# A change to a kernel

A Trainium2 kernel in raw Bass. Each change is traced through the code before it is run; then its result is given, and at the end why.

## The inputs

From the reference program:

~~~python
D_MODEL = 1024
BATCH = 1
SEQ = 256
DEPTH = 2
EPS = 1e-6
M_HEADS = 4
M_DH = D_MODEL // 8
M_W = M_HEADS * M_DH
M_CHUNK = 128
CONV_K = 4
B_HEADS = 8
B_DH = D_MODEL // 16
B_W = B_HEADS * B_DH
MOBA_BLOCK = 256
MOBA_TOPK = 3
MOBA_QCHUNK = 64
C_HEADS = 8
C_DH = D_MODEL // 16
C_VDH = 2 * C_DH
C_W = C_HEADS * C_VDH
C_QBLOCK = 128
PEER_HEADS = 8
PEER_NKEYS = 128
PEER_N = PEER_NKEYS * PEER_NKEYS
PEER_DK = 256
PEER_TOPK = 16
PEER_TOK_CHUNK = 128
IN_EVEN = 4 * M_W + 2 * M_HEADS + 3 * B_W
MIX_EVEN = M_W + B_W
IN_ODD = 4 * C_HEADS * C_DH + C_HEADS * C_VDH
N_EVEN = (DEPTH + 1) // 2
N_ODD = DEPTH // 2
DEPTH_2 = 1
HEAD_DIM = 64
MEM_LEN = 256
GRID_W = 64
NA_HEADS = D_MODEL // (2 * HEAD_DIM)
NA_WIN_ROWS = 8
NA_WIN_COLS = 16
DIL_PAIRS = ((128, 1), (512, 4), (2048, 16))
DIL_GROUPS = len(DIL_PAIRS)
DIL_HEADS_PER_GROUP = D_MODEL // (4 * HEAD_DIM)
DIL_HEADS = DIL_GROUPS * DIL_HEADS_PER_GROUP
DIL_BLOCK = 128
MEM_HEADS = 4
T5_BUCKETS = 32
T5_MAX_DIST = 1024
def setup_inputs(seed=0):
    out = dict(first_inputs(seed))
    for name, value in second_inputs(seed + 1).items():
        if name != "x":
            out[name + "_2"] = value
    return out
def setup_inputs(seed=0):
    import zlib
    import numpy as np
    out = dict(_drawn_inputs(seed))
    spreads = {}
    factors = {'norm_mix_g': 2.987,
     'ev_igate_b': 8.0,
     'ev_mnorm_g': 2.896,
     'ev_qn_g': 3.937,
     'ev_kn_g': 5.23,
     'od_qn_g': 4.071,
     'od_kn_g': 3.066,
     'g_mix_2': 2.908,
     'qk_gain_2': 3.791,
     't5_table_2': 3.173,
     'g_mem_2': 8.0,
     'b_r1_2': 50.44,
     'b_r2_2': 27.112,
     'od_onorm_g': 3.363,
     'na_rpb_2': 5.596,
     'g_ffn_2': 8.0}
    for name, (base, spread) in spreads.items():
        noise = np.random.default_rng([zlib.crc32(name.encode()), seed]).standard_normal(out[name].shape)
        drawn = base * np.exp(spread * noise) if base else spread * noise
        out[name] = jnp.asarray(drawn.astype(out[name].dtype))
    for name, factor in factors.items():
        out[name] = (out[name] * factor).astype(out[name].dtype)
    return out
~~~

## The kernel

This version passes the check below. Parts that the changes do not touch are left out, as marked.

~~~python
import math
from contextlib import ExitStack
import numpy as np
import concourse.bass as bass
from concourse import mybir
F32 = mybir.dt.float32
U32 = mybir.dt.uint32
ALU = mybir.AluOpType
ACT = mybir.ActivationFunctionType
AX = mybir.AxisListType
P = 128
HALF = P // 2
D = 1024
S = 256
T = S // P
KT = D // P
EPS = 1e-6
NEG = -1e30
RING = 4
CH = 512
M_HEADS, M_DH = 4, 128
B_HEADS, C_HEADS, NA_HEADS, MEM_HEADS = 8, 8, 8, 4
DIL_GROUPS, DIL_HPG = 3, 4
DIL_PAIRS = ((128, 1), (512, 4), (2048, 16))
GRID_W, NA_KR, NA_KC = 64, 15, 31
T5_BUCKETS, T5_MAX_DIST = 32, 1024
LAM_INIT = 0.8 - 0.6 * math.exp(-0.3)
PEER_H, NKEYS, TOPK = 8, 128, 16
PEER_N = NKEYS * NKEYS
SLOTS = PEER_H * TOPK
UNITS = T * PEER_H
PICKS = 2 * UNITS * TOPK
ROWS = 8
DIAGS = 8
IN1, OUT1, WQ1 = 12, 4, 8
PARTS = IN1 + OUT1 + WQ1
N_EXP, N_GRP, PER_GRP = 32, 4, 8
ROW_HOMES = (0, 1, 2, 3, 4, 5, 6, 7)
MOE_RING = 6
AHEAD = 8
QUAD = 4
QUADS = N_EXP // QUAD
CAP = P // QUAD
FULL = CAP
PIECES = 12
C_ID, C_DIST, C_MASKT, C_NAM, C_BLK, C_IOTA = 0, 128, 512, 768, 832, 960
C_SEL = C_IOTA + P
C_N = C_SEL + 1
C_COND, C_GAIN, C_MIX1, C_CONV, C_GATE, C_GATEB, C_ROUTE = (C_N + o for o in (0, 8, 18, 26, 58, 122, 124))
C_ALL = C_ROUTE + 288
VECS = 20
MIX_VECS = (12, 13, 14, 15)
MIX_ORDER = ((0, 0), (1, 0), (0, 1), (1, 1), (2, 0), (3, 0), (2, 1), (3, 1))
VEC_PARTS = ((0, 0), (0, 2), (2, 3), (3, 5), (5, 6), (6, 8), (8, 10), (10, 12))
G_EVQ, G_EVK, G_ODQ, G_ODK, G_NAQ, G_NAK, G_DLQ, G_DLK, G_MMQ, G_MMK = range(10)
TW = 2 * S - 1
RW = 2 * GRID_W - 1
NDR = 7
def slope(h):
    return 2.0 ** (-8.0 * (h + 1) / 8)
def shape_constants():
    c = np.zeros((P, C_N), np.float32)
    p = np.arange(P)[:, None]
    c[:, C_ID:C_ID + P] = np.eye(P)
    dist = p + P - np.arange(3 * P)[None]
    c[:, C_DIST:C_DIST + 3 * P] = np.where(dist >= 0, dist, -NEG)
    c[:, C_MASKT:C_MASKT + S] = np.where(p <= np.arange(S)[None], 0, NEG)
    qc = p % GRID_W
    first = np.clip(qc - 8, 0, GRID_W - 16)
    kc = np.arange(GRID_W)[None]
    c[:, C_NAM:C_NAM + GRID_W] = np.where((kc >= first) & (kc < first + 16), 0, NEG)
    c[:, C_BLK:C_BLK + P] = (p // 64) == (np.arange(P)[None] // 64)
    c[:, C_IOTA:C_IOTA + P] = np.arange(P)[None]
    c[:, C_SEL:C_SEL + 1] = p % 32 == 0
    rel = np.arange(TW) - (S - 1)
    nb = T5_BUCKETS // 2
    exact = nb // 2
    n = np.abs(rel)
    nf = np.maximum(n, 1).astype(np.float32)
    large = exact + (np.log(nf / np.float32(exact)) / np.float32(math.log(T5_MAX_DIST / exact))
                     * np.float32(nb - exact)).astype(np.int32)
    bucket = (rel > 0) * nb + np.where(n < exact, n, np.minimum(large, nb - 1))
    onehot = np.zeros((T5_BUCKETS, TW), np.float32)
    onehot[bucket, np.arange(TW)] = 1
    dmask = np.zeros((DIL_HPG, DIL_GROUPS, TW), np.float32)
    for g, (win, dil) in enumerate(DIL_PAIRS):
        dmask[:, g] = np.where((rel % dil == 0) & (n <= win // 2), 0, NEG)
    return c, onehot, dmask
def weight_stream():
# ... lines 90 to 92 left out
    for n in (2, 3, 0, 1):
        slots.append(("ada", view("ada_w", 0, n * CH), [("part", n), ("quarters", n)]))
    vecs = [("vec", view("ada_w", l, n * CH), [("sum" if l == 0 or n >= 10 else "row", l, n)])
# ... lines 96 to 122 left out
    rows("out0", ("ev_w_out", 0), CH, ("y", CH))
    vec(4)
    for n in range(4):
        slots.append(("wq0", view("peer_wq", 0, n * CH), [("tile0", 0, 4 * n)]))
# ... lines 127 to 132 left out
    for n in range(2):
        rows("out2", ("w_out_2", 0), n * CH, ("y", n * CH))
# ... lines 135 to 160 left out
def last_segments(v):
# ... lines 162 to 168 left out
    for h in range(NA_HEADS):
        bias = [na_bias[:, h, (2 - 2 * t) * GRID_W:(2 - 2 * t) * GRID_W + S] for t in range(T)]
        home = (flat_y, flat_h)[h // 4][:, h % 4 * CH:(h % 4 + 1) * CH]
        seg(h, 0, 4, h, bias, (zn, 64 * h), home, 0, [stat[:, 2 * h + t:2 * h + t + 1] for t in range(T)])
    wide = [spare[:, 0:3 * CH], spare[:, 3 * CH:6 * CH], flat_y[:, 0:3 * CH], flat_h[:, 0:3 * CH]]
    for pair in range(2):
        for g in range(DIL_GROUPS):
            for h in (2 * pair, 2 * pair + 1):
# ... lines 177 to 179 left out
                seg(NA_HEADS + h, 8, 14, i, bias, (zn, 512 + 64 * i), wide[h][:, g * CH:(g + 1) * CH], free,
                    [stat[:, 16 + 6 * h + 3 * t + g:17 + 6 * h + 3 * t + g] for t in range(T)], g == 0, g == DIL_GROUPS - 1)
    for h in range(MEM_HEADS):
        home = (flat_y[:, 3 * CH:4 * CH], flat_h[:, 3 * CH:4 * CH], work[:, 0:CH], work[:, CH:2 * CH])[h]
# ... lines 184 to 186 left out
def program(nc, a, out):
    ctx = ExitStack()
    with ctx:
# ... lines 190 to 194 left out
        x = sb("x", [P, T, D])
        h = sb("h", [P, T, D])
        y_g2 = sb("y_g2", [P, 4 * D])
        y = y_g2[:, 0:T * D].rearrange("p (t n) -> p t n", t=T)
        g2 = y_g2[:, T * D:4 * D].rearrange("p (l n) -> p l n", l=2)
        hT = sb("hT", [P, KT, S])
        mod = sb("mod", [P, 5 * D])
        arena = sb("arena", [P, 32768])
        ring = arena[:, 0:RING * KT * CH].rearrange("p (r n) -> p r n", r=RING)
# ... lines 204 to 206 left out
        gvec = sb("gvec", [P, D])
        cst = sb("cst", [P, C_ALL])
        ada_b = sb("ada_b", [24, CH])
# ... lines 210 to 215 left out
        ada_rows = sb("ada_rows", [P, 3, CH])
# ... lines 217 to 229 left out
        mix_part = [flat_h[:, CH:2 * CH], flat_h[:, 3 * CH:4 * CH]]
        ada_part = [work[:, 0:CH], work[:, CH:2 * CH]]
# ... lines 232 to 239 left out
        rowbuf = [arena[:, 2048 * b:2048 * (b + 1)] for b in ROW_HOMES]
# ... lines 241 to 265 left out
        op = ctx.enter_context(nc.psum_tensor("summed", [P, 2, 512], F32))
# ... lines 267 to 333 left out
        row_in = [sem(f"row_in{i}") for i in range(ROWS)]
# ... lines 335 to 412 left out
        place, before, use, taken, held = [], [], [], {}, [0] * RING
# ... lines 414 to 423 left out
        for m, n in enumerate(phase_slots["in0"]):
            in_order += [n] + vec_slots[slice(*VEC_PARTS[m])]
# ... lines 426 to 452 left out
        def rows_left(r):
            return PICKS - ROWS + max(ROW_HOMES.index(2 * r), ROW_HOMES.index(2 * r + 1)) + 1
        NLOADS = 3
        THIRD = 3 * SLOTS
        def landed(n):
            return 16 * (n // ROWS + 1)
# ... lines 459 to 464 left out
        flat_y = y_g2[:, 0:T * D]
# ... lines 466 to 471 left out
        causal_home = [work[:, CH * j:CH * (j + 1)] for j in range(4)] + [tk[:, CH * j:CH * (j + 1)] for j in range(3)] + [work[:, 0:CH]]
        last_segs, wide = last_segments(views)
        B0, U0 = len(att["moba"][1]), len(att["moba"][0])
        turned_last = [tk[:, 4608:5120], tk[:, 5120:5632], work[:, 2 * CH:3 * CH], work[:, 3 * CH:4 * CH]]
        den_last = stat[:, 64:96]
        CONVS = 6
        weighed_w = [flat_y[:, CH * (i - 18):CH * (i - 17)] if i >= 18 else flat_h[:, CH * ((i + (i >= 16) * 2) % 4):CH * ((i + (i >= 16) * 2) % 4 + 1)]
                     for i in range(VECS)]
        turned_p = [y[:, t, CH:2 * CH] for t in range(T)]
# ... lines 481 to 509 left out
        diag = tk[:, 2816:3840].rearrange("p (d n) -> p d n", d=DIAGS)
# ... lines 511 to 548 left out
        t5_tab = flat_y[0:T5_BUCKETS, 3 * CH:3 * CH + 12]
# ... lines 550 to 554 left out
        route = zbuf[:, 6400:6400 + 256]
        route_u = zbuf[:, 6656:6688].bitcast(U32)
        hot0 = zbuf[:, 6688:6704].rearrange("p (t n) -> p t n", t=T)
        hot1 = zbuf[:, 6704:6720].rearrange("p (t n) -> p t n", t=T)
        picked_in = zbuf[:, 6720:6784].rearrange("p (t n) -> p t n", t=T)
        w_in = zbuf[:, 7064:7128].rearrange("p (t n) -> p t n", t=T)
        picked = zbuf[:, 6800:6864].rearrange("p (t n) -> p t n", t=T)
        rank = zbuf[:, 6864:6928].rearrange("p (t n) -> p t n", t=T)
        w_over = zbuf[:, 6928:6992].rearrange("p (t n) -> p t n", t=T)
        below = zbuf[:, 6992:7056].rearrange("p (t n) -> p t n", t=T)
        over = zbuf[:, 7056:7058]
        flag = zbuf[:, 7058:7059].bitcast(U32)
        all_ones = gvec[:, 0:P]
        earlier = gvec[:, P:2 * P]
        xe = mod[:, 0:1024].rearrange("p (k n) -> p k n", k=KT)
        eout = mod[:, 1024:2048]
        selT = mod[:, 2048:2304].rearrange("p (t n) -> p t n", t=T)
        sel = mod[:, 2304:2560].rearrange("p (t n) -> p t n", t=T)
        selg = mod[:, 2560:2816].rearrange("p (t n) -> p t n", t=T)
        hid = mod[:, 2816:3328].rearrange("p (f n) -> p f n", f=4)
        hid_rows = mod[:, 3328:3840]
        block = ctx.enter_context(nc.Block())
        def piece_bank(n, t):
            return (tp, op)[n % 2][:, t, n // 2 * S:(n // 2 + 1) * S]
        w_e = [a["w1_2"][0], a["w3_2"][0], a["w2_2"][0]]
        def spill_view(s, j):
            return moe_slot[s].rearrange("p (k c) -> p k c", k=KT if j < 2 else 4)
        def spill_src(j, e):
            v = w_e[j].rearrange("e (k p) n -> p e k n", p=P)
            if isinstance(e, int):
                return v[:, e, :, :]
            return v[:, bass.ds(e, 1), :, :].rearrange("p o k n -> p (o k) n")
        def piece_place(q, n):
            if isinstance(q, int) and q == 0 and n < AHEAD:
                return n
            return (n + PIECES - AHEAD) % MOE_RING
        def piece_landed(q, n):
            if isinstance(q, int) and q == 0 and n < AHEAD:
                return 16
            if piece_place(q, n) < 4:
                return q * 32 + (32 if n >= AHEAD else 16)
            return q * 32 + (16 if n >= MOE_RING else 0)
        def piece_src(q, n):
            if isinstance(q, int):
                return a["moe_pieces"][q, n]
            return a["moe_pieces"][bass.ds(q, 1), n, :, :].rearrange("o p n -> p (o n)")
        @block.sync
        def _(sync):
            sync.dma_start(cst[:], a["cst"]).then_inc(loaded, 16)
            sync.dma_start(ada_b[:], a["ada_b"].rearrange("l (n c) -> (l n) c", n=12)).then_inc(loaded, 16)
            sync.dma_start(x[:], a["x"][0].rearrange("(t p) n -> p t n", p=P)).then_inc(loaded, 16)
            def load_weights(n):
                if before[n] is not None:
                    slot_free(sync, before[n])
                sync.dma_start(ring[:, place[n], :], a["w_slots"][n]).then_inc(w_landed[place[n]], 16)
            for n in range(phase_slots["in2"][0]):
                load_weights(n)
            sync.wait_ge(h_ready, T)
            sync.wait_ge(y_ready, 1)
            for q in range(q_of(T, 2)):
                if q == WQ1:
                    sync.wait_ge(sub_done, 4 + PEER_H)
                    sync.dma_start(keys, a["peer_keys"][1].rearrange("c n d -> n c d")).then_inc(loaded, 16)
                if q >= 2:
                    sync.wait_ge(d_mm, q - 1)
                p = q if q < WQ1 else WQ1 + (q - WQ1) % PARTS if q < q_of(T, 0) else WQ1 + PARTS + q - q_of(T, 0)
                sync.dma_start(ring1[q % 2], a["w_parts"][p]).then_inc(w1_in[q % 2], 16)
            sync.wait_ge(x_ready, T + 5)
            for t in range(T):
                sync.dma_start(mem_rows[t], a["mem_2"][0][t * P:(t + 1) * P, :]).then_inc(loaded, 16)
            for i in range(len(IN2_PARTS)):
                q = q_of(T, 2 + i)
                sync.wait_ge(d_mm, q - 1)
                sync.dma_start(ring2[q % 2], a["w_parts"][WQ1 + PARTS + 2 + i]).then_inc(w1_in[q % 2], 16)
            for n in range(phase_slots["in2"][0], phase_slots["in2"][0] + RING):
                sync.wait_ge(vsum, rows_left(place[n]))
                sync.dma_start(ring[:, place[n], :], a["w_slots"][n]).then_inc(w_landed[place[n]], 16)
            for n in range(phase_slots["in2"][0] + RING, len(slots)):
                load_weights(n)
            def first_piece(n):
                sync.dma_start(moe_slot[n], piece_src(0, n)).then_inc(p_in[n], 16)
            def next_piece(q, n):
                r = piece_place(q, n)
                sync.dma_start(moe_slot[r], piece_src(q, n)).then_inc(p_in[r], 16)
            for n in range(2):
                held = len(slots) - RING + n
                sync.wait_ge(gemm_done, group_end(held))
                first_piece(n)
            sync.wait_ge(y_ready, 2)
            for n in range(RING, MOE_RING + 1):
                first_piece(n)
            sync.wait_ge(gemm_done, g_n)
            for n in range(2, RING):
                first_piece(n)
            sync.wait_ge(x_ready, 5 * T + 1)
            first_piece(MOE_RING + 1)
            for n in range(AHEAD, PIECES):
                sync.wait_ge(p_used, n - AHEAD + 1)
                next_piece(0, n)
            for n in range(PIECES):
                sync.wait_ge(p_used, PIECES + n - (AHEAD if n < AHEAD - MOE_RING else MOE_RING) + 1)
                next_piece(1, n)
            with sync.Fori(2, QUADS) as q:
                for n in range(PIECES):
                    sync.wait_ge(p_used, q * PIECES + (n - MOE_RING + 1))
                    next_piece(q, n)
            for n in range(4):
                sync.wait_ge(scat_read, 4 * (QUADS - 1) + 2 * n + 2)
                sync.dma_start(out[0][:, n * S:(n + 1) * S].rearrange("(t p) n -> p t n", p=P),
                               x[:, :, n * S:(n + 1) * S]).then_inc(out_done, 16)
            sync.wait_ge(flag_ready, 1)
            with sync.If(sync.value_load(flag[0:1, 0:1], min_val=0, max_val=2 * S) > 0):
                sync.wait_ge(p_used, PIECES * QUADS)
                for s in range(MOE_RING):
                    e, j = divmod(s, 3)
                    sync.dma_start(spill_view(s, j), spill_src(j, e)).then_inc(p_in[s], 16)
                with sync.Fori(1, N_EXP // 2) as i:
                    for s in range(MOE_RING):
                        e, j = divmod(s, 3)
                        if j < 2:
                            sync.wait_ge(e_up, i * 8 + (4 * e + 2 * j + 2 - 8))
                        else:
                            sync.wait_ge(e_down, i * 8 + (4 * e + 4 - 8))
                        sync.dma_start(spill_view(s, j), spill_src(j, i * 2 + e)).then_inc(p_in[s], 16)
                sync.wait_ge(x_ready, 6 * T + 1)
                sync.wait_ge(out_done, 16 * 2 * T)
                sync.dma_start(out[0].rearrange("(t p) n -> p t n", p=P), x[:]).then_inc(out_done, 16)
                sync.wait_ge(out_done, 16 * (2 * T + 1))
            sync.wait_ge(out_done, 16 * 2 * T)
        @block.gpsimd
        def _(pool):
            own = [0]
            def link(ins):
                own[0] += 1
                ins.then_inc(pool_own, 1)
                pool.wait_ge(pool_own, own[0])
            def load_gain(n, src):
                if n >= 1:
                    pool.wait_ge(gvec_used, T * n)
                row = bass.AP(tensor=src.tensor, offset=src.offset, ap=[[0, P], [1, D]])
                pool.dma_start(gvec[:], row).then_inc(gvec_in, 16)
            def gate_and_square():
                pool.wait_ge(sig_done, 1)
                pool.wait_ge(lam_in, 48)
                pool.tensor_tensor(mo_sig, mo_sig, mnorm.unsqueeze(1).to_broadcast([P, T, CH]), ALU.mult).then_inc(sig_done, 1)
                pool.wait_ge(mm_read, M_HEADS)
                for t in range(T):
                    pool.tensor_tensor(h[:, t, 0:CH], y[:, t, 0:CH], y[:, t, 0:CH], ALU.mult).then_inc(hn_sq, 1)
# ... lines 703 to 746 left out
            for n in range(PICKS):
                b = n % ROWS
# ... lines 749 to 756 left out
                if n >= ROWS:
                    pool.wait_ge(vsum, n - ROWS + 1)
# ... lines 759 to 761 left out
                pool.indirect_dma_start(rowbuf[b], None, a["peer_uv"].rearrange("l n d -> (l n) d"),
                                        bass.IndirectOffsetOnAxis(ap=idx[:, col(n):col(n) + 1], axis=0)).then_inc(row_in[b], 16)
# ... lines 764 to 776 left out
        def _(pe):
            def project(name, part=slice(None), tile=None):
# ... lines 779 to 943 left out
            def last_projection():
                steps = [((), ()), ((0, 1), ()), ((2, 3), ()), ((4, 5), ()), ((6, 7), (0, 1)), ((8, 9), (2, 3))]
                for m, (sums, spreads) in enumerate(steps):
                    project("in2", slice(m, m + 1))
# ... lines 948 to 1059 left out
            def mix(i):
                if i < len(MIX_ORDER):
                    k, j = MIX_ORDER[i]
                    project("mix", slice(k, k + 1), tile=j)
# ... lines 1064 to 1071 left out
                pe.wait_ge(gates_g, 1)
                pe.wait_ge(em_ready, 1)
                for c, row in enumerate((G_, EM_)):
                    for t in range(T):
                        mm = pe.transpose(tp[:, 0, 4 * (2 * c + t):4 * (2 * c + t) + 4], row[:, t * P:(t + 1) * P], ident[0:4, 0:4])
                mm.then_inc(gates_t, 1)
            def mlstm():
                pe.wait_ge(silu_done, 8)
                pe.wait_ge(gates_c, 1)
                def scores(hh):
                    if hh >= 2:
                        pe.wait_ge(mm_p, hh - 1)
                        pe.wait_ge(mm_arg, hh - 1)
                    q, k = zt(hh), zt(4 + hh)
                    pe.matmul(tp[:, hh % 2, 0:S], ident[0:4, hh:hh + 1].to_broadcast([4, P]), NM_,
                              start=True, stop=True).then_inc(mm_b, 1)
                    pe.matmul(sp_[:, hh % 2, 0:S], k[:, 0:P], q, start=True, stop=True)
                    pe.matmul(sp_[:, hh % 2, S:S + P], k[:, P:S], q[:, P:S], start=True, stop=True).then_inc(mm_s, 1)
                mix(0)
                scores(0)
                for hh in range(M_HEADS):
                    if hh + 1 < M_HEADS:
                        scores(hh + 1)
                        mix(2 * hh + 1)
                    else:
                        pe.wait_ge(mm_arg, M_HEADS)
                        head_spread("moba", 0)
                        head_spread("moba", 1)
                    pe.wait_ge(mm_p, hh + 1)
                    if hh == 1:
                        pe.wait_ge(qk_root, 1)
                    if hh >= 2:
                        pe.wait_ge(mm_read, hh - 1)
                    pt = ml_p[:, hh % 2, :]
                    o = op[:, hh % 2, :]
                    for rhs, c0, w in ((None, 0, P), (ones1, S, 1)):
                        for t in range(T):
                            for u in range(t + 1):
                                r = ones1[:, 0:1] if rhs is not None else zn[:, u, P * hh:P * (hh + 1)]
                                mm = pe.matmul(o[:, c0 + t * w:c0 + (t + 1) * w], pt[:, (t + u) * P:(t + u + 1) * P], r,
                                               start=u == 0, stop=u == t)
                    mm.then_inc(mm_o, 1)
                    if hh < 2:
                        mix(2 * hh + 2)
            def turn_keys(l):
                if l == 0:
                    pe.wait_ge(keys_in, 16)
                else:
                    pe.wait_ge(loaded, 16 * (NLOADS + 1))
                for c in range(2):
                    mm = pe.transpose(sp_[:, 1, c * P:(c + 1) * P], keys[:, c, :], ident)
                mm.then_inc(keys_t, 1)
                if l:
                    pe.wait_ge(keys_m, l + 1)
            def score_first(m):
                n = scores_of(0, 0, 2 * m)
                if n >= 2:
                    pe.wait_ge(sub_moved, n - 1)
                for c in range(4):
                    mm = pe.matmul(sp_[:, n % 2, c * P:(c + 1) * P], zt(4 * m + c)[:, 0:P], keysT[:, c % 2, :],
                                   start=True, stop=True)
                mm.then_inc(sub_done, 1)
            def score_part(l, t, head):
                n = scores_of(l, t, head)
                pe.wait_ge(d_moved, q_of(2 * l + t - 2, IN1 + OUT1 + head) + 1)
                pe.wait_ge(sub_moved, n - 1)
                for c in range(2):
                    mm = pe.matmul(sp_[:, n % 2, c * P:(c + 1) * P], zt1[:, head % 2, c, :], keysT[:, c, :], start=True, stop=True)
                mm.then_inc(sub_done, 1)
            summed = [0]
            def sum_row(n):
                if n % SLOTS == 0 and n:
                    pe.wait_ge(sum_read, n // SLOTS)
                pe.wait_ge(diag_ready, n + 1)
                for b in range(2):
                    for i in range(0, P, HALF):
                        o = (i + b * HALF) % P
                        mm = pe.matmul(op[o:o + HALF, b, :], diag[i:i + HALF, n % DIAGS, i:i + HALF],
                                       rowbuf[n % ROWS][i:i + HALF, D + b * 512:D + (b + 1) * 512],
                                       start=n % SLOTS == 0, stop=n % SLOTS == SLOTS - 1, skip_group_check=True)
                mm.then_inc(vsum, 1)
            def rows_to(n):
                while summed[0] < n:
                    sum_row(summed[0])
                    summed[0] += 1
            def spread_ada(i):
                m = 4 + i
                r = 32 * (m % 4)
                if i >= 2:
                    pe.wait_ge(ada_moved, i - 1)
                pe.matmul(gp[:, i % 2, :], quarter[r:r + 1, :].to_broadcast([1, P]), ada_rows[r:r + 1, m // 4, :],
                          start=True, stop=True).then_inc(ada_spread, 1)
            def spread_columns():
                pe.wait_ge(ada_moved, 6)
                for m in range(4):
                    r = 32 * m
                    bank = (gp, tp)[m // 2][:, m % 2, :]
                    for c in range(4):
                        mm = pe.matmul(bank[:, c:c + 1], ada_rows[r:r + 1, 0, c * P:(c + 1) * P], quarter[r:r + 1, :],
                                       start=True, stop=True)
                mm.then_inc(modc_mm, 1)
            def first_layer_rows():
                for s in range(2, 103):
                    rows_to(s - 1)
                    if s == 14:
                        pe.wait_ge(h_ready, T + 2)
                        turn_rows(h[:, 1, :])
                    if s >= 24 and (s - 24) % 4 == 0 and (s - 24) // 4 < 6:
                        spread_ada((s - 24) // 4)
                    if s == 50:
                        spread_columns()
                    if s == 84:
                        hT_ready()
                        pe.wait_ge(modc_moved, 1)
                    if 84 <= s < 84 + 2 * WQ1 and s % 2 == 0:
                        part(-1, IN1 + OUT1 + (s - 84) // 2)
                    if 87 <= s < 87 + 2 * WQ1 and s % 2 == 1:
                        score_part(0, 1, (s - 87) // 2)
            def turn_tile(src, t):
                for b in range(2):
                    for c in range(4):
                        k = 4 * b + c
                        mm = pe.transpose(tp[:, b, c * P:(c + 1) * P], src[:, t, k * P:(k + 1) * P], ident)
                    mm.then_inc(d_turned, 1)
            def part(t, p):
                q = q_of(t, p)
                w = ring1[q % 2].rearrange("p (k c) -> p k c", k=KT)
                bank = gp[:, q % 2, 0:S]
                tok = slice(P, S) if t else slice(0, P)
                pe.wait_ge(w1_in[q % 2], 16 * (q // 2 + 1))
                if q >= 2:
                    pe.wait_ge(d_moved, q - 1)
                if 8 <= p < 16:
                    for k in range(KT):
                        mm = pe.matmul(bank, hT[:, k, tok], w[:, k, :], start=k == 0, stop=k == KT - 1)
                else:
                    for c in range(2):
                        for k in range(KT):
                            mm = pe.matmul(bank[:, c * P:(c + 1) * P], w[:, k, c * P:(c + 1) * P], hT[:, k, tok],
                                           start=k == 0, stop=k == KT - 1)
                mm.then_inc(d_mm, 1)
            def sum_squares(t, j):
                pe.wait_ge(d_sq, 4 * t + j + 1)
                pe.matmul(sp_[32 * j:32 * (j + 1), 0, :], blk[:, 48:80], squares[j % 2], start=True, stop=True).then_inc(d_sqsum, 1)
            def spread_roots(t, j):
                pe.wait_ge(d_sqinv, t + 1)
                if j >= 2:
                    pe.wait_ge(d_qk, 4 * t + j - 1)
                for half in range(2):
                    r = 32 * j + 16 * half
                    mm = pe.matmul(tp[64 * half:64 * (half + 1), j % 2, :], ident[:, r:r + 1].to_broadcast([P, 64]), root64,
                                   start=True, stop=True)
                mm.then_inc(d_sqspread, 1)
            def head_scores(t, hh):
# ... lines 1226 to 1348 left out
            for m in range(7):
                project("in0", slice(m, m + 1))
# ... lines 1351 to 1359 left out
                project("vec", slice(*VEC_PARTS[m]))
            for i in range(len(QK["moba"])):
                head_sum("moba", i)
            project("vec", slice(10, 12))
# ... lines 1364 to 1374 left out
            project("vec", slice(12, 14))
            hT_ready()
            for m in range(RING):
                project("wq0", slice(m, m + 1))
                if m < 2:
                    project("vec", slice(14 + m, 15 + m))
# ... lines 1381 to 1388 left out
            rows_to(PICKS)
# ... lines 1390 to 1397 left out
            project("out2", slice(0, 1), tile=1)
            turn_normed(0, 4 * T + 1)
            project("out2", slice(1, 2), tile=1)
# ... lines 1401 to 1452 left out
            def up(p):
# ... lines 1454 to 1458 left out
                for j in range(2):
                    for kk in range(4):
# ... lines 1461 to 1466 left out
                        for k in range(2):
                            for e in range(QUAD):
                                c = slice(e * CAP, (e + 1) * CAP)
# ... lines 1470 to 1499 left out
            def down(p):
# ... lines 1501 to 1503 left out
                for b in range(4):
# ... lines 1505 to 1507 left out
                    for f in range(4):
                        for e in range(QUAD):
                            c = slice(e * CAP, (e + 1) * CAP)
# ... lines 1511 to 1546 left out
        def _(act):
# ... lines 1548 to 1552 left out
            def move(name, part=slice(None), tile=None):
                for n in phase_slots[name][part]:
                    for i, grp in enumerate(slots[n][2]):
# ... lines 1556 to 1562 left out
                        elif grp[0] == "quarters":
                            dst = mod[:, grp[1] * CH:(grp[1] + 1) * CH]
                        elif grp[0] == "sum":
                            _, l, m = grp
                            dst = mod[:, m * CH:(m + 1) * CH] if m < 10 else g2[:, l, (m - 10) * CH:(m - 9) * CH]
# ... lines 1568 to 1580 left out
                        else:
                            buf, c0 = grp[2]
                            dst = (zn if buf == "zn" else y)[:, grp[1], c0:c0 + CH]
# ... lines 1584 to 1611 left out
            def last_projection():
                for m in range(6):
                    move("in2", slice(m, m + 1))
# ... lines 1615 to 1621 left out
                move("in2", slice(6, 7))
# ... lines 1623 to 1625 left out
                move("in2", slice(7, 8))
# ... lines 1627 to 1705 left out
            def mix(i):
                if i < len(MIX_ORDER):
                    k, j = MIX_ORDER[i]
                    move("mix", slice(k, k + 1), tile=j)
# ... lines 1710 to 1737 left out
            def weigh_row(n):
# ... lines 1739 to 1744 left out
                if n >= DIAGS:
                    act.wait_ge(vsum, n - DIAGS + 1)
                act.activation(diag[:, n % DIAGS, :], ident, ACT.Copy, scale=coef[:, c:c + 1]).then_inc(diag_ready, 1)
# ... lines 1748 to 1758 left out
            def first_layer_rows():
                for s in range(2, 126):
# ... lines 1761 to 1765 left out
                    if s >= 26 and (s - 26) % 4 == 0 and (s - 26) // 4 < 6:
                        i = (s - 26) // 4
                        act.wait_ge(ada_spread, i + 1)
                        act.activation(mod[:, (4 + i) * CH:(5 + i) * CH], gp[:, i % 2, :], ACT.Copy).then_inc(ada_moved, 1)
# ... lines 1770 to 1793 left out
            def move_part(t, p):
                q = q_of(t, p)
                tok = slice(t * P, (t + 1) * P)
# ... lines 1797 to 1871 left out
            def half_square(t, b, added, n):
                act.wait_ge(added, n)
                act.activation(h[:, t, b * CH:(b + 1) * CH], x[:, t, b * CH:(b + 1) * CH], ACT.Square,
                               accum_out=small[:, 46 + b:47 + b]).then_inc(sumsq, 1)
            def half_root(n):
                act.wait_ge(sumsq, 4 + 2 * (n - 3 - 2 * T))
                act.wait_ge(d_sumsq, n + 1)
                act.activation(small[:, 21:22], small[:, 47:48], ACT.Sqrt, scale=1.0 / D, bias=small[:, 48:49]).then_inc(d_root, 1)
# ... lines 1880 to 1910 left out
            for m in range(7):
                move("in0", slice(m, m + 1))
# ... lines 1913 to 1918 left out
                move("vec", slice(*VEC_PARTS[m]))
# ... lines 1920 to 1923 left out
            move("vec", slice(10, 12))
# ... lines 1925 to 1931 left out
            move("vec", slice(12, 14))
            act.wait_ge(lam_s, 1)
            act.activation(small[:, 42:44], small[:, 40:42], ACT.Exp).then_inc(lam_e, 1)
            for m in range(RING):
# ... lines 1936 to 1939 left out
                move("wq0", slice(m, m + 1))
                if m < 2:
                    move("vec", slice(14 + m, 15 + m))
# ... lines 1943 to 1947 left out
            rows_to(PICKS)
# ... lines 1949 to 2021 left out
        def _(v):
# ... lines 2023 to 2027 left out
            def input_norm():
# ... lines 2029 to 2031 left out
                v.tensor_scalar(small[:, 60:62], small[:, 60:62], 1.0 / D, EPS, ALU.mult, ALU.add).then_inc(sumsq, 1)
# ... lines 2033 to 2039 left out
                for half in range(2):
                    c = slice(half * CH, (half + 1) * CH)
# ... lines 2042 to 2046 left out
                for half in range(2):
                    c = slice(half * CH, (half + 1) * CH)
# ... lines 2049 to 2053 left out
            def modrow(i):
                return mod[:, i * D:(i + 1) * D]
# ... lines 2056 to 2317 left out
            def pick_round(rows, best, where, r):
                part = slice(8 * r, 8 * r + 8)
                for s, b in zip(rows, best):
                    ins = v.max(b[:, part], s)
                link(ins)
                for s, b, w in zip(rows, best, where):
                    ins = v.max_index(w[:, part], b[:, part], s)
                link(ins)
            def put_out(rows, best):
                for s, b in zip(rows, best):
                    ins = v.match_replace(s, b[:, 0:8], s, -3e38)
                link(ins)
            def topk(l, t, u, stage):
                unit = PEER_H * (2 * l + t) + u
                c0 = col(TOPK * unit)
                halves = [sub[:, u, c, :] for c in range(2)], [top[:, c, :] for c in range(2)], [topi[:, c, :] for c in range(2)]
                gt = gate[:, c0:c0 + TOPK]
                if stage == 0:
                    v.wait_ge(sub_moved, scores_of(l, t, u) + 1)
                    pick_round(*halves, 0)
                if stage == 1:
                    put_out(halves[0], halves[1])
                    pick_round(*halves, 1)
                if stage == 2:
                    v.tensor_copy(topf, topi)
                    link(v.tensor_tensor(cand.rearrange("p (i j) -> p i j", i=TOPK),
                                         top[:, 0, :].unsqueeze(2).to_broadcast([P, TOPK, TOPK]),
                                         top[:, 1, :].unsqueeze(1).to_broadcast([P, TOPK, TOPK]), ALU.add))
                    pick_round([cand], [score], [pos], 0)
                if stage == 3:
                    put_out([cand], [score])
                    pick_round([cand], [score], [pos], 1)
                if stage == 4:
                    v.tensor_scalar(gt, score, score[:, 0:1], None, ALU.subtract).then_inc(top_ready, 1)
                    v.tensor_scalar(posp[:, 0, :], pos, 4, None, ALU.logical_shift_right)
                    link(v.tensor_scalar(posp[:, 1, :], pos, 15, None, ALU.bitwise_and))
                    link(v.tensor_copy(posf, posp))
                if stage == 5:
                    for c in range(2):
                        ins = v.tensor_tensor(hot[:, c], posf[:, c, :].unsqueeze(2).to_broadcast([P, TOPK, TOPK]),
                                              iota.unsqueeze(1).to_broadcast([P, TOPK, TOPK]), ALU.is_equal)
                    link(ins)
                    for c in range(2):
                        ins = v.tensor_tensor(hot[:, c], hot[:, c], topf[:, c, :].unsqueeze(1).to_broadcast([P, TOPK, TOPK]), ALU.mult)
                    link(ins)
                if stage == 6:
                    link(v.tensor_reduce(num, hot, AX.X, ALU.add))
                    link(v.tensor_scalar(num[:, 0, :], num[:, 0, :], float(NKEYS), float(l * PEER_N), ALU.mult, ALU.add))
                    v.tensor_tensor(idx[:, c0:c0 + TOPK], num[:, 0, :], num[:, 1, :], ALU.add).then_inc(idx_ready, 1)
                if stage == 7:
                    v.wait_ge(gate_e, unit + 1)
                    link(v.tensor_reduce(gsum2[:, 0:1], gt, AX.X, ALU.add))
                    link(v.reciprocal(gsum2[:, 1:2], gsum2[:, 0:1]))
                    v.tensor_scalar(gt, gt, gsum2[:, 1:2], None, ALU.mult).then_inc(gate_ready, 1)
            dotted = [0]
            def dot_row(n):
                l, t = tile_of(n)
                c = col(n)
                v.wait_ge(row_in[n % ROWS], landed(n))
                if n:
                    v.wait_ge(udot, n)
                v.tensor_tensor_reduce(y[:, t, :], rowbuf[n % ROWS][:, 0:D], h[:, t, :], 1.0, 0.0, ALU.mult, ALU.add,
                                       dots[:, c:c + 1]).then_inc(udot, 1)
                phase, row = divmod(n, SLOTS)
                if row in PICK_ROWS[min(phase, 1)]:
                    topk(l, t, *PICK_ROWS[min(phase, 1)][row])
            def rows_to(n):
                while dotted[0] < n:
                    dot_row(dotted[0])
                    dotted[0] += 1
            def first_units(l, t, s):
                if s >= 93:
                    topk(l, t, (s - 93) // 8, (s - 93) % 8)
            def gated(l, t):
                v.tensor_tensor(y[:, t, 0:CH], g2[:, l, 0:CH], op[:, 0, :], ALU.mult)
                for i in range(0, P, HALF):
                    o = P - HALF - i
                    ins = v.tensor_tensor(y[o:o + HALF, t, CH:D], g2[i:i + HALF, l, CH:D], op[i:i + HALF, 1, :], ALU.mult)
                link(ins)
            def retrieved(l, t):
                n = SLOTS * (2 * l + t + 1)
                v.wait_ge(vsum, n)
                v.wait_ge(udot, n)
                gated(l, t)
                v.sem_inc(sum_read, 1)
                v.tensor_tensor(x[:, t, :], x[:, t, :], y[:, t, :], ALU.add).then_inc(x_ready, 1)
                v.wait_ge(x_ready, (T + 1, T + 3, T + 5, T + 6)[2 * l + t])
            def first_layer_rows():
                for s in range(2, 125):
                    rows_to(s)
                    if s == 3:
                        topk(0, 0, 1, 7)
                    if s == 4:
                        first_residual(1)
                        sum_of_squares(1)
                    if s == 8:
                        first_norm(1)
                    if s == 54:
                        v.wait_ge(modc_moved, 1)
                        v.scalar_tensor_tensor(out=modc[:, KT:2 * KT], in0=modc[:, KT:2 * KT], scalar=1.0, in1=mix1_g,
                                               op0=ALU.add, op1=ALU.mult).then_inc(modc_ready, 1)
                    first_units(0, 1, s)
            def sum_of_squares(t):
                link(v.tensor_tensor_reduce(h[:, t, :], x[:, t, :], x[:, t, :], 1.0, 0.0, ALU.mult, ALU.add, small[:, 20:21]))
                v.tensor_scalar(small[:, 20:21], small[:, 20:21], 1.0 / D, EPS, ALU.mult, ALU.add).then_inc(d_sumsq, 1)
            def bias_max(t, hh):
                n = C_HEADS * t + hh
                nk = (t + 1) * P
                k = 2 * (hh % 4)
                dst = soft[t][hh % 4].rearrange("p (c n) -> p c n", c=2)[:, :, 0:nk]
                v.wait_ge(a_scored, n + 1)
                if hh >= 4:
                    v.wait_ge(a_turned, n - 3)
                link(v.scalar_tensor_tensor(out=dst, in0=dist[:, (1 - t) * P:(1 - t) * P + nk].unsqueeze(1).to_broadcast([P, 2, nk]),
                                            scalar=-slope(hh), in1=sp_[:, :, hh % 2 * S:hh % 2 * S + nk],
                                            op0=ALU.mult, op1=ALU.add))
                v.tensor_reduce(nmax[:, k:k + 2], dst, AX.X, ALU.max, negate=True).then_inc(a_max, 1)
            def head_out(t, hh):
                n = C_HEADS * t + hh
                d = den[:, 2 * (hh % 4):2 * (hh % 4) + 2]
                o = gp[:, hh % 2, S:2 * S]
                dst = y[:, t, P * hh:P * (hh + 1)]
                v.wait_ge(a_out, n + 1)
                link(v.reciprocal(d, d))
                link(v.tensor_tensor(d[:, 1:2], d[:, 1:2], small[:, 44:45], ALU.mult))
                link(v.tensor_scalar(dst, o[:, 0:P], d[:, 0:1], None, ALU.mult))
                v.scalar_tensor_tensor(out=dst, in0=o[:, P:2 * P], scalar=d[:, 1:2], in1=dst, op0=ALU.mult,
                                       op1=ALU.add).then_inc(a_y, 1)
            def second_layer(t):
                base = SLOTS * (t + 1)
                for s in range(2, 125):
                    rows_to(base + s)
                    if s == 2:
                        retrieved(0, t)
                        sum_of_squares(t)
                    if s == 4:
                        v.wait_ge(d_root, 2 + 2 * t + 1)
                        link(v.reciprocal(small[:, 22:23], small[:, 21:22]))
                        v.tensor_scalar(h[:, t, :], x[:, t, :], small[:, 22:23], None, ALU.mult).then_inc(d_h, 1)
                    if s == 28:
                        v.wait_ge(d_sqroot, t + 1)
                        v.reciprocal(root64, root64).then_inc(d_sqinv, 1)
                    if s in (34, 35, 36, 37):
                        j = s - 34
                        z = zq[:, 4 * j:4 * j + 4, :] if j < 2 else zk[:, 4 * (j - 2):4 * (j - 1), t * P:(t + 1) * P]
                        g = G_ODQ if j < 2 else G_ODK
                        v.wait_ge(d_sqspread, 4 * t + j + 1)
                        v.scalar_tensor_tensor(out=z, in0=z, scalar=gains[:, g:g + 1],
                                               in1=tp[:, j % 2, :].rearrange("p (c n) -> p c n", c=4),
                                               op0=ALU.mult, op1=ALU.mult).then_inc(d_qk, 1)
                    if s in (47, 51, 55, 59):
                        head_out(t, (s - 47) // 2)
# ... lines 2470 to 2502 left out
            def last_residual(t, b):
                g = group_of[phase_slots["out2"][b], t]
                c = slice(b * CH, (b + 1) * CH)
# ... lines 2506 to 2508 left out
            def first_half_sum(n):
                v.wait_ge(sumsq, n)
                v.tensor_scalar(small[:, 48:49], small[:, 46:47], 1.0 / D, EPS, ALU.mult, ALU.add).then_inc(d_sumsq, 1)
            def last_norm(t):
# ... lines 2513 to 2516 left out
                for b in range(2):
                    c = slice(b * CH, (b + 1) * CH)
# ... lines 2519 to 2529 left out
            def last_retrieved():
                v.wait_ge(vsum, PICKS)
                v.wait_ge(udot, PICKS)
                gated(1, 1)
                for b in range(2):
                    c = slice(b * CH, (b + 1) * CH)
                    v.tensor_tensor(x[:, 1, c], x[:, 1, c], y[:, 1, c], ALU.add).then_inc(x_ready, 1)
                v.wait_ge(x_ready, 4 * T + 1)
            def mix2_norm_halves():
# ... lines 2539 to 2542 left out
                v.scalar_tensor_tensor(out=h[:, 1, 0:CH], in0=x[:, 1, 0:CH], scalar=small[:, 22:23], in1=gvec[:, 0:CH],
                                       op0=ALU.mult, op1=ALU.mult).then_inc(h_ready, 1)
                v.scalar_tensor_tensor(out=h[:, 1, CH:D], in0=x[:, 1, CH:D], scalar=small[:, 22:23], in1=gvec[:, CH:D],
# ... lines 2546 to 2548 left out
            def memory_rows():
# ... lines 2550 to 2557 left out
                v.tensor_scalar(small[:, 60:62], small[:, 60:62], 1.0 / D, EPS, ALU.mult, ALU.add).then_inc(sumsq, 1)
# ... lines 2559 to 2607 left out
            rows_to(PICKS)
# ... lines 2609 to 2708 left out
            def select(p):
                for e2 in range(QUAD):
                    for t in range(T):
                        def at(q):
                            return q[:, t, p * QUAD + e2:p * QUAD + e2 + 1] if isinstance(p, int) else q[:, t, bass.ds(p * QUAD + e2, 1)]
                        c = slice(e2 * CAP, (e2 + 1) * CAP)
# ... lines 2715 to 2782 left out
def kernel(**inputs):
# ... lines 2784 to 2813 left out
    give("w_slots", _np.stack([lines(_np.asarray(inputs[name])[l][:, c0:c0 + CH]) for _, (name, l, c0), _ in weight_stream()]))
    give("w_parts", _np.stack([lines(_np.asarray(inputs[name])[l][:, c0:c0 + S]) for name, l, c0 in part_stream()]))
    w1, w3, w2 = (_np.asarray(inputs[k])[0] for k in ("w1_2", "w3_2", "w2_2"))
    ups = [w.reshape(QUADS, QUAD, 4, 2, P, 512).transpose(0, 2, 4, 1, 3, 5).reshape(QUADS, 4, P, KT * CH) for w in (w1, w3)]
    down = w2.reshape(QUADS, QUAD, 4, P, 4, S).transpose(0, 4, 3, 1, 2, 5).reshape(QUADS, 4, P, KT * CH)
    give("moe_pieces", _np.concatenate(ups + [down], axis=1))
    give("peer_uv", _np.concatenate([_np.asarray(inputs["peer_u"]), _np.asarray(inputs["peer_v"])], axis=2))
    out = nc.dram_tensor("out_0_dram", (1, S, D), _mybir.dt.float32, kind="ExternalOutput").ap()
# ... lines 2822 to 2824 left out
~~~

## The check

Each version is built for the chip and then run in the instruction-level simulator with its race detector on. The run must end, and the outputs must be finite and agree with the reference within bounds. A version can fail by a data race, a semaphore race, a deadlock, NaN or inf, wrong values, a read of memory that it has not written, or a refusal by the build. The simulator fills memory that was never written with NaN and refuses most reads of bytes that still belong to an earlier tile.

## Change 1, to the kernel above

~~~diff
--- before.py
+++ after.py
@@ -9,7 +9,7 @@
 ACT = mybir.ActivationFunctionType
 AX = mybir.AxisListType
 P = 128
-HALF = P // 2
+STRIP = P // 4
 D = 1024
 S = 256
 T = S // P
@@ -1143,11 +1143,11 @@
                 if n % SLOTS == 0 and n:
                     pe.wait_ge(sum_read, n // SLOTS)
                 pe.wait_ge(diag_ready, n + 1)
-                for b in range(2):
-                    for i in range(0, P, HALF):
-                        o = (i + b * HALF) % P
-                        mm = pe.matmul(op[o:o + HALF, b, :], diag[i:i + HALF, n % DIAGS, i:i + HALF],
-                                       rowbuf[n % ROWS][i:i + HALF, D + b * 512:D + (b + 1) * 512],
+                for b in range(4):
+                    for i in range(0, P, STRIP):
+                        o = (i + b * STRIP) % P
+                        mm = pe.matmul(op[o:o + STRIP, b // 2, b % 2 * S:(b % 2 + 1) * S], diag[i:i + STRIP, n % DIAGS, i:i + STRIP],
+                                       rowbuf[n % ROWS][i:i + STRIP, D + b * S:D + (b + 1) * S],
                                        start=n % SLOTS == 0, stop=n % SLOTS == SLOTS - 1, skip_group_check=True)
                 mm.then_inc(vsum, 1)
             def rows_to(n):
@@ -2389,10 +2389,13 @@
                 if s >= 93:
                     topk(l, t, (s - 93) // 8, (s - 93) % 8)
             def gated(l, t):
-                v.tensor_tensor(y[:, t, 0:CH], g2[:, l, 0:CH], op[:, 0, :], ALU.mult)
-                for i in range(0, P, HALF):
-                    o = P - HALF - i
-                    ins = v.tensor_tensor(y[o:o + HALF, t, CH:D], g2[i:i + HALF, l, CH:D], op[i:i + HALF, 1, :], ALU.mult)
+                v.tensor_tensor(y[:, t, 0:S], g2[:, l, 0:S], op[:, 0, 0:S], ALU.mult)
+                for b in range(1, 4):
+                    c = slice(b * S, (b + 1) * S)
+                    for i in range(0, P, STRIP):
+                        o = (i + b * STRIP) % P
+                        ins = v.tensor_tensor(y[i:i + STRIP, t, c], g2[o:o + STRIP, l, c], op[o:o + STRIP, b // 2, b % 2 * S:(b % 2 + 1) * S],
+                                              ALU.mult)
                 link(ins)
             def retrieved(l, t):
                 n = SLOTS * (2 * l + t + 1)
~~~

### Trace

1. The diff, hunk by hunk.
 - Constants: `HALF = 64` is replaced by `STRIP = P // 4 = 32`.
 - `sum_row`: 2 × 2 matmuls of 64 × 64 × 512 become 4 × 4 matmuls of 32 × 32 × 256. They write both banks of `op`, read `diag` and `rowbuf`, and increment `vsum`.
 - `gated`: one full-width multiply of 512 columns plus two half-partition ones become one of 256 columns plus twelve 32-partition ones. They read `g2` and `op` and write `y`.

2. Indices in `sum_row`. For b = 0, o = i and the target is `op[o, 0, 0:256]`. For b = 1, o = (i + 32) % 128 and the target is `op[o, 0, 256:512]`. For b = 2, o = (i + 64) % 128 and the target is `op[o, 1, 0:256]`. For b = 3, o = (i + 96) % 128 and the target is `op[o, 1, 256:512]`. The moving operand is columns D + 256b to D + 256(b+1), and its last end is D + 1024 = 2048, the width of `rowbuf`. All 1024 columns are covered once for each token strip, and nothing runs out of bounds.

3. Are the operands legal? `lhsT` and `rhs` both start at partition i in {0, 32, 64, 96}, and the output starts at o in the same set. The Trainium skill's TensorE page allows row and column tile starts at exactly these. An output of 256 fp32 columns is 1 KiB, inside one bank. Unchanged code also writes `sp_[32 * j:32 * (j + 1), 0, :]` up to j = 3, so a column tile at 96 is no new shape. No build refusal appears here.

4. Does the diagonal block give the right product? `diag[i:i+32, slot, i:i+32]` is the coefficient diagonal for tokens i to i+31. The result for those tokens therefore lands at partitions o to o+31. For b = 1, i = 96, o = 0: tokens 96 to 127 sit in partitions 0 to 31. The mapping is consistent so far.

5. Does `gated` undo that mapping? It uses the same `o = (i + b * STRIP) % P`, reads `op[o:o + STRIP, b // 2, ...]` with the same column formula, and writes `y[i:i + STRIP, t, c]`. For b = 3, i = 32, o = 0 the matmul wrote tokens 32 to 63 to partitions 0 to 31 of bank 1, columns 256 to 511, and the multiply puts them in `y` rows 32 to 63, columns 768 to 1023. `g2` is read at o. The old code also read `g2` at the PSUM operand's partitions, and columns 0:CH use `g2` in place on all partitions. Its visible "sum" moves give a broadcast modulation row, though the code that fills it is partly left out. The operands are one SBUF and one PSUM tensor, within the one-PSUM-input limit. The addressing closes.

6. Order around `gated`. `v.wait_ge(vsum, n)` precedes it, and `link(ins)` waits on the last multiply before `v.sem_inc(sum_read, 1)`. The thirteen instructions are on the in-order Vector queue, so the last one's completion stands behind the earlier twelve. The last multiply is still the one linked, as it was before. In `sum_row` the wait on `sum_read` for n = 128, 256, 384 stays in front of the first overwrite. `mm.then_inc(vsum, 1)` still sits on the last of the sixteen matmuls, and MATMULs complete in program order. `diag` and `rowbuf` reuse through `vsum` is therefore unaffected. `vsum` still counts one per row, so `rows_left` and the gpsimd wait keep their arithmetic.

7. What do the start flags do when two column halves share a bank? `start=n % SLOTS == 0` is given on every matmul of row 0. The PSUM page states that a starting matmul clears the written bits of the whole 2 KiB bank on each 32-partition quadrant it writes, whichever columns it names.
 - Old, n = 0: bank 0 is touched only by b = 0, with i = 0 writing quadrants 0 and 1 and i = 64 writing quadrants 2 and 3. Bank 1 is touched only by b = 1. Each bank × quadrant gets exactly one start.
 - New, n = 0, bank 0, quadrant 0: b = 0, i = 0 starts, writes columns 0:256 and sets their bits. Then b = 1, i = 96 has o = 0 and starts too. It clears the bits of all 512 columns, then writes 256:512 and sets only those.
 - After row 0, columns 0:256 hold row 0's data with their bits clear. The same happens in quadrants 1 to 3, and in bank 1, where b = 3 clears what b = 2 set.

8. Following it to row 1. `start` is False, so b = 0 writes columns 0:256 where the bits are clear: it overwrites and sets the bits. Row 0's product is lost there. Columns 256:512 have bits set and accumulate properly. At a middle row such as n = 60 all bits are set and everything adds. At n = 127 the stop flag changes nothing. The sums then hold 127 rows in model columns 0:256 and 512:768, and 128 rows in the rest.

9. Does this repeat or get masked? It recurs at n = 128, 256 and 384, so each of the four layer/token tiles loses its first row in half the columns. No memset or separate seed is printed, and `skip_group_check=True` disables an objection to interleaved groups. The lost row is slot 0 of a tile. If picks are used in `col` order it is the first head's best pick, with the largest gate of that head; the definition of `col` is left out. In any ordering a real selected expert row is dropped for every token.

10. Could the loss be within tolerance? `gated` multiplies the sum by `g2`, and its callers add it to `x`. The result feeds norms, attention, later routing and MoE choices, so an error of one in 128 picks spreads further. The bounds are not printed, which leaves a small chance. The data stays finite: the overwritten value is replaced by another finite product.

11. A second question: PE writes against PE writes. Bank 0, quadrant 1 is written by row tile 32 (b = 0, i = 32) and then by row tile 0 (b = 1, i = 0), only three matmuls apart. The PSUM page says different row tiles writing one bank × quadrant together collide. The old rotation kept each bank × quadrant to one row tile. Here matmuls with different row groups may overlap and no wait separates them, so this is a real hardware hazard. Whether the simulator's detector reports PE against PE on one in-order queue is not established by printed lines.

12. Weighing. Addressing, legality, semaphores and the undo in `gated` hold. The double start per bank × quadrant happens on every schedule and drops row 0 in half the columns of all four tiles. The row-tile collision depends on overlap and ranks second. The forecast is finite outputs that disagree with the reference.

Verdict before the run: it gives wrong values (chance of passing: 6 in 100).

### Result

The version failed with a data race.

~~~text
PsumBankConflict: PSUM bank conflict (core 0): PE WRITE(summed) and the earlier PE WRITE(summed) both use PSUM bank 6, partitions 32-63, and nothing orders them: the earlier instruction is PE instruction #612 and engine PE is only synchronized with PE instructions through #606. PSUM collision: two Tensor Engine matmuls from different row tiles (stationary operands at SBUF partitions 32 and 0, tiling mode 32x32) write the same PSUM bank quadrant (partitions 32-63 and 32-63) without ordering. The PE array runs different row tiles of one tiling mode concurrently; on trn2 this is NRT error 1004 (PSUM_COLLISION) at 4 or more fp32 columns per matmul and silently wrong sums at 1-2 columns.
Prior Instruction I-3544 :  PE Matmult out=[dt.float32@summed_set+32768:[[1024, 32], [1, 256]]] in=[dt.float32@arena_set+1049600:[[32768, 32], [1, 256]], dt.float32@arena_set+1076000:[[32768, 32], [1, 32]]] start_tensor_calc=True stop_tensor_calc=False tile_size=(32, 32) tile_position=(32, 32) 
Current Instruction I-3547 :  PE Matmult out=[dt.float32@summed_set+33024:[[1024, 32], [1, 256]]] in=[dt.float32@arena_set+1280:[[32768, 32], [1, 256]], dt.float32@arena_set+27392:[[32768, 32], [1, 32]]] start_tensor_calc=True stop_tensor_calc=False tile_size=(32, 32) tile_position=(0, 32) 
~~~

## Trying a fix

Step 11 found it: I-3544 is `b = 0, i = 32`, I-3547 is `b = 1, i = 0`, both in bank 6, partitions 32-63. Each bank quadrant needs one row tile, so rotation must follow `b // 2`, in `gated` too. Step 7's second start is mended alongside.

~~~diff
--- before.py
+++ after.py
@@ -1146,8 +1146,8 @@
                 for b in range(4):
                     for i in range(0, P, STRIP):
-                        o = (i + b * STRIP) % P
+                        o = (i + b // 2 * STRIP) % P
                         mm = pe.matmul(op[o:o + STRIP, b // 2, b % 2 * S:(b % 2 + 1) * S], diag[i:i + STRIP, n % DIAGS, i:i + STRIP],
                                        rowbuf[n % ROWS][i:i + STRIP, D + b * S:D + (b + 1) * S],
-                                       start=n % SLOTS == 0, stop=n % SLOTS == SLOTS - 1, skip_group_check=True)
+                                       start=n % SLOTS == 0 and b % 2 == 0, stop=n % SLOTS == SLOTS - 1, skip_group_check=True)
                 mm.then_inc(vsum, 1)
             def rows_to(n):
@@ -2394,5 +2394,5 @@
                     c = slice(b * S, (b + 1) * S)
                     for i in range(0, P, STRIP):
-                        o = (i + b * STRIP) % P
+                        o = (i + b // 2 * STRIP) % P
                         ins = v.tensor_tensor(y[i:i + STRIP, t, c], g2[o:o + STRIP, l, c], op[o:o + STRIP, b // 2, b % 2 * S:(b % 2 + 1) * S],
                                               ALU.mult)
~~~

Bank 0 now maps row tile `i` to quadrant `i`, and bank 1 shifts it by 32 partitions, so no bank quadrant sees two row tiles. The even block's start clears the bits for both halves; the odd block then overwrites its clear columns and adds from the next row on. `gated` undoes the same map, and the `vsum` count stays. The odd block relies on those bits, and a left-out user of `op` could still conflict; both risks look small. Chance of passing: 88 in 100.

The patched version passed the check.

The run confirms that the collision is gone and the outputs agree with the reference within the check's bounds, though the patched version was not run on a chip. The patch cures the fault without added waits; neither the start edit nor the rotation was tested alone. It keeps the 32-partition strips and 256-column blocks but gives up half of the sixteen row and column tile pairs. "must follow `b // 2`" is too strong: a wait between the two writes would also order them.

## Why change 1 failed

The deciding rule is that TensorE matmuls from different row tiles of one tiling mode must not write one bank and quadrant without ordering; the message and the Trainium skill's PSUM page both give it. Before the change, `o = (i + b * HALF) % P` rotated once per bank, which left each bank quadrant to one row tile on every row.

A chip can be harmed too: the message gives error 1004 for such writes at 4 or more fp32 columns per matmul, and each matmul here has 256.

The trace in hindsight. Step 12 went wrong in its weighing. Step 11 had rightly found the row-tile collision and left open whether the detector reports it. Step 12 put it second because it "depends on overlap", and forecast finite outputs that disagree with the reference. One in-order PE queue does not count as ordering here. The check lists data races, and the PSUM page gives this PE against PE pair as a measured collision that software must synchronize. The printed loop has no wait among its sixteen matmuls, so the unordered pair exists at the first row, on every schedule, before any output is compared.

Steps 7 and 8, the second start clearing the first half's written bits, follow from the PSUM page. Their numerical effect was not run, because the race came first. In the patched version each bank quadrant receives one starting matmul per tile of rows, from the even block.

To carry over. When a change alters the row or column tiles of TensorE matmuls, tabulate row tile against PSUM bank and 32-partition quadrant. Two row tiles of one tiling mode that write one entry with nothing but the queue to order them can collide, even where their columns are disjoint.
